# A change to a kernel

A Trainium2 kernel in Tile for eight cores. Each change is traced through the code before it is run; then its result is given, and at the end why.

## The inputs

From the reference program:

~~~python
D_MODEL = 2048
BATCH = 1
SEQ = 256
DEPTH = 1
CHUNK = 64
EPS = 1e-6
M_WIDTH = D_MODEL // 2
M_HEADS = 4
M_HEAD_DIM = M_WIDTH // M_HEADS
CONV_WIDTH = 4
S_WIDTH = D_MODEL // 4
S_GROUP = 16
S_GROUPS = S_WIDTH // S_GROUP
S_STATE = 64
STEP_MIN = 1e-3
STEP_MAX = 1e-1
N_BRANCH = 2
IN_COLS = 2 * M_WIDTH + S_WIDTH + N_BRANCH * D_MODEL
FFN_HIDDEN = ((-(-8 * D_MODEL // 3) + 255) // 256) * 256
kernel_name = 'hybrid_mlstm_s5_gated_block'
_first_inputs = setup_float32
_narrow_inputs = setup_float32
~~~

The reference program's inputs, by name, type and shape, before any split over the cores:

~~~text
x: bfloat16 [1, 256, 2048]
norm_mix_g: bfloat16 [1, 2048]
w_in: bfloat16 [1, 2048, 6656]
conv_w: bfloat16 [1, 4, 1024]
conv_b: bfloat16 [1, 1024]
w_q: bfloat16 [1, 4, 256, 256]
w_k: bfloat16 [1, 4, 256, 256]
w_v: bfloat16 [1, 4, 256, 256]
w_if: bfloat16 [1, 3072, 8]
b_if: bfloat16 [1, 8]
mh_norm_g: bfloat16 [1, 1024]
skip: bfloat16 [1, 1024]
w_up_m: bfloat16 [1, 1024, 2048]
s5_a_re: bfloat16 [1, 32, 64]
s5_a_im: bfloat16 [1, 32, 64]
s5_log_step: bfloat16 [1, 32]
s5_b_re: bfloat16 [1, 32, 64, 16]
s5_b_im: bfloat16 [1, 32, 64, 16]
s5_c_re: bfloat16 [1, 32, 16, 64]
s5_c_im: bfloat16 [1, 32, 16, 64]
s5_d: bfloat16 [1, 512]
w_glu: bfloat16 [1, 512, 512]
b_glu: bfloat16 [1, 512]
w_up_s: bfloat16 [1, 512, 2048]
b_gate: bfloat16 [1, 4096]
w_out: bfloat16 [1, 2048, 2048]
norm_ffn_g: bfloat16 [1, 2048]
w_ffn_gate: bfloat16 [1, 2048, 5632]
w_ffn_up: bfloat16 [1, 2048, 5632]
w_ffn_down: bfloat16 [1, 5632, 2048]
norm_final_g: bfloat16 [2048]
~~~

## The kernel

This version passes the check below. Parts that the changes do not touch are left out, as marked.

~~~python
import math
import numpy as np
import ml_dtypes
import concourse.bass as bass
from concourse import mybir
from concourse.libnrt import PhysicalAddress, logical_to_physical_core_id
from concourse.replica_groups import get_dma_mask_from_physical
BF = mybir.dt.bfloat16
F32 = mybir.dt.float32
AF = mybir.ActivationFunctionType
OP = mybir.AluOpType
ALL8 = ("core_a", "core_b", "hbm")
HEAD = ("core_a", "core_b")
EPS = 1e-6
MAGIC = 12582912.0
def input_shard_spec():
    return {
        "conv_w": (None, None, HEAD),
        "conv_b": (None, HEAD),
        "w_q": (None, HEAD, None, None),
        "w_k": (None, HEAD, None, None),
        "w_v": (None, HEAD, None, None),
# ... lines 23 to 40 left out
def _consts():
    p = np.arange(128)
    ident = np.eye(128)
    ones = np.ones((128, 128))
    maskc = np.zeros((128, 2, 2, 64))
    for j in range(2):
        for q in range(2):
            g = 2 * j + q
            maskc[64 * q:64 * q + 64, 0, j, 16 * g:16 * g + 16] = 1
            maskc[64 * q:64 * q + 64, 1, j, 16 * g:16 * g + 16] = -1
    wide = np.zeros((128, 256))
    wide[p, 67 + 4 * (p % 16)] = 1
    selres = np.zeros((128, 2, 2, 128))
    for pp in range(128):
        r, q = pp // 16, pp % 16
        for tt in range(2):
            selres[pp, tt, r % 2, tt * 64 + 4 * q + r // 2] = 1
    selg = np.zeros((128, 128))
    for fc in range(4):
        selg[fc, fc::4] = 1
    mask0 = np.where(p[:, None] <= np.arange(256)[None, :], 1.0, 0.0)
    mask1 = np.where(p[:, None] <= np.arange(128)[None, :], 1.0, 0.0)
    cb = np.concatenate([ident, -ident, ones, maskc.reshape(128, 256), mask0, mask1,
                         wide, selres.reshape(128, 512), selg], axis=1)
    iota = np.broadcast_to(np.arange(256, dtype=np.float64), (128, 256))
    sel2 = (p[:, None] // 4 == p[None, :] // 4).astype(np.float64)
    cf = np.concatenate([iota, sel2], axis=1)
    pc = np.zeros((8, 128, 258))
    for c in range(8):
        h = c // 2
# ... lines 71 to 76 left out
def kernel(tc, ins, outs):
    nc = tc.nc
    out = outs[0]
    V, S, G, T, SP = nc.vector, nc.scalar, nc.gpsimd, nc.tensor, nc.sync
    ncb, ncf, npc = _consts()
    dcb = nc.inline_tensor(ncb, name="cb_tab")
    dcf = nc.inline_tensor(ncf, name="cf_tab")
    dpc = nc.inline_tensor(npc, name="pc_tab")
    pid = SP.partition_id()
    par = pid % 2
    hd = pid // 2
    SYNC = mybir.DependencyInfo(mybir.DependencyClass.Sync, mybir.DependencyReason.DATA)
# ... lines 89 to 95 left out
    ):
        places = {
            "xs": (pra, 0), "wx": (pra, 8), "xT": (pra, 16), "wg0": (pra, 24), "wg1": (pra, 32), "wop": (pra, 40), "wu": (pra, 44),
            "bu": (pra, 0), "y1": (pra, 2), "y2": (pra, 4), "zz": (pra, 6),
            "lf": (pra, 8), "Fc": (pra, 9), "av": (pra, 10), "Mx": (pra, 11), "e2": (pra, 12), "zt": (pra, 13), "om": (pra, 14), "skx": (pra, 15),
            "wfd0": (pra, 0), "wfd1": (pra, 4), "wfd2": (pra, 8), "wfd3": (pra, 12), "wfd4": (pra, 16), "wfd5": (pra, 20),
            "wf1": (pra, 24),
            "jk0": (prb_, 12), "jk1": (prb_, 14), "jk2": (prb_, 16), "jk3": (prb_, 18), "jk4": (prb_, 4), "jk5": (prb_, 6),
            "wglu": (prb_, 0), "wum": (prb_, 8), "wout": (prb_, 12),
            "hT": (prb_, 12), "db0": (prb_, 0), "db1": (prb_, 2), "db2": (prb_, 4), "db3": (prb_, 6), "gf": (prb_, 8), "db4": (prb_, 7), "jkf0": (prb_, 10), "jkf1": (prb_, 10), "zg0": (prb_, 16), "zg1": (prb_, 18),
            "ph": (prc, 0), "gt0": (prc, 0), "gt1": (prc, 2), "scm": (prb_, 4), "qa": (prb_, 6), "sky": (prb_, 7), "rd": (prc, 2),
        }
        def sb(shape, dt, name):
            if name in places:
                p, o = places[name]
                return p.tile(shape, dt, name=name, tag=name, offset=o * 1024)
            return pool.tile(shape, dt, name=name)
        def tp(shape, dt, tag):
            return tmp.tile(shape, dt, name=tag, tag=tag)
        cnt = [0]
        def ps(shape, dt=F32):
            cnt[0] += 1
            return psp.tile(shape, dt, name="ps%d" % cnt[0], tag="b")
        def ld(out, in_, eng=None, after=None):
            d = (eng or SP).dma_start(out=out, in_=in_)
            if after is not None:
                tc.add_manual_dep(d.ins, after.ins.name, SYNC, reason="order of loads")
            return d
        with tc.manual_schedule():
            rG = sb([64, 256], F32, "rG")
            rS = sb([64, 8, 256], BF, "rS")
            rM = sb([128, 8, 256], BF, "rM")
            rMg = [sb([128, 8, 256], BF, "rMg%d" % j) for j in range(2)]
            rX = [sb([128, 8, 256], BF, "rX%d" % j) for j in range(2)]
            rQ = sb([8, 256], F32, "rQ")
            rR = sb([128, 2, 256], BF, "rR")
            dparts = ((0, (0, 1)), (0, (2, 3)), (1, (0, 1)), (1, (2,)), (1, (3,)))
            rD = [sb([128, len(f), 512], BF, "rD%d" % j) for j, (_, f) in enumerate(dparts)]
            rE = sb([128, 8, 256], BF, "rE")
            rO = [sb([128, 8, 256], BF, "rO%d" % j) for j in range(2)]
            xs = sb([128, 2, 2048], BF, "xs")
            xv = ins["x"][0].rearrange("(tt p) d -> p tt d", p=128)
            cb = sb([128, 1920], BF, "cb")
            cf = sb([128, 384], F32, "cf")
            pc = sb([128, 258], F32, "pc")
            gmix = sb([128, 16], BF, "gmix")
# ... lines 142 to 146 left out
            s5d = sb([64, 1], BF, "s5d")
            sB = sb([128, 2, 2, 16], BF, "sB")
            sC = sb([64, 2, 64], BF, "sC")
            W = ins["w_in"][0].rearrange("(p k) c -> p k c", k=16)
            wx = sb([128, 16, 128], BF, "wx")
            wu = sb([128, 16, 64], BF, "wu")
            wop = sb([128, 16, 128], BF, "wop")
# ... lines 154 to 186 left out
            WIF = ins["w_if"][0]
# ... lines 188 to 201 left out
            def load_gate(b, i, after=None):
                return ld(wg[b][:, 8 * i:8 * i + 8, :], W[:, 8 * i:8 * i + 8, bass.ds(2560 + b * 2048 + pid * 256, 256)], after=after)
            load_gate(1, 0)
            wglu = sb([128, 4, 512], BF, "wglu")
            wum = sb([128, 8, 256], BF, "wum")
            wus = sb([128, 4, 256], BF, "wus")
            xo = sb([128, 2, 256], BF, "xo")
            g4 = sb([4, 512], BF, "g4")
            ident = cb[:, 0:128]
            negI = cb[:, 128:256]
            ones = cb[:, 256:384]
            maskc = cb[:, 384:640].rearrange("p (s j c) -> p s j c", s=2, j=2)
            mask = cb[:, 640:1024]
            wide = cb[:, 1024:1280]
            selres = cb[:, 1280:1792]
            selg = cb[:, 1792:1920]
            iota = cf[:, 0:256]
            sel2 = cf[:, 256:384]
            cc_cm = tc.collective(replica_groups=[list(range(8))],
                                  shared_outs=[t[:] for t in (rG, rS, rM, *rMg, *rX, rQ, rR, *rD, rE, *rO)], sems=18)
            with cc_cm as cc:
                sems = iter(cc.sems)
                def exch(dst, src, dst_tile, **kw):
                    sem = next(sems)
                    inc = cc.remote_dma_broadcast_einops(dst, src, remote_sem=sem, **kw)
                    cc.wait_inc(sem, inc, acquire=[dst_tile[:]])
                epst = sb([128, 1], F32, "epst")
                hpi = sb([128, 1], F32, "hpi")
                zero = sb([128, 1], F32, "zero")
                onec = sb([128, 1], F32, "onec")
                lne = sb([128, 1], F32, "lne")
                ones8 = sb([8, 128], F32, "ones8")
                wz = sb([128, 512], BF, "wz")
                xm = sb([128, 2, 260], BF, "xm")
                V.memset(wz[:], 0.0)
                pair = (V.partition_id() // 2) * 2
                for t, v in ((epst, EPS), (hpi, math.pi / 2), (zero, 0.0), (onec, 1.0), (lne, math.log(EPS)), (ones8, 1.0)):
                    V.memset(t[:], v)
                V.memset(xm[:, :, 0:4], 0.0)
                def warm(n):
                    pw_ = ps([128, 512])
                    for _ in range(n):
                        T.matmul(pw_[:, 0:256], lhsT=wz[:, 0:128], rhs=wz[:, 0:256], start=True, stop=True)
                warm(22)
                pcA = sb([128, 14], F32, "pcA")
                pcAb = sb([128, 8], BF, "pcAb")
# ... lines 248 to 268 left out
                def sumsq(eng, tt, slot, o, n):
                    jk = sb([128, 1024], BF, "jk%d" % jkn[0])
                    jkn[0] += 1
                    xa = xs[:, tt, o:o + n]
                    if eng is S:
                        S.activation(jk[:, 0:n], xa, AF.Square, accum_out=ss[:, tt, slot:slot + 1])
                    else:
                        V.scalar_tensor_tensor(out=jk[:, 0:n], in0=xa, scalar=1.0, in1=xa, op0=OP.mult, op1=OP.mult, accum_out=ss[:, tt, slot:slot + 1])
                def radd(tt):
                    V.tensor_reduce(out=sst[:, tt:tt + 1], in_=ss[:, tt, :], axis=mybir.AxisListType.X, op=OP.add)
                def rnorm(tt):
                    S.activation(r1[:, tt:tt + 1], sst[:, tt:tt + 1], AF.Ln, scale=1.0 / 2048, bias=epst[:])
                    S.activation(r1[:, tt:tt + 1], r1[:, tt:tt + 1], AF.Exp, scale=-0.5)
                def mkdg(tt):
                    V.tensor_scalar(out=dg[:, tt, :], in0=ident, scalar1=r1[:, tt:tt + 1], scalar2=None, op0=OP.mult)
                xsv = xs[:].rearrange("p tt (q k) -> p tt k q", k=16)
                ptb = {}
                def xpose(tt, b):
                    pt = ps([128, 4, 128])
                    for kk in range(4):
                        T.matmul(pt[:, kk, :], lhsT=xsv[:, tt, 4 * b + kk, :], rhs=dg[:, tt, :], start=True, stop=True)
                    ptb[tt, b] = pt
                def evac_dve(tt, b):
                    V.tensor_tensor(out=xT[:, 4 * b:4 * b + 4, tt * 128:tt * 128 + 128], in0=ptb[tt, b][:],
                                    in1=gmf[:, 4 * b:4 * b + 4].unsqueeze(2).to_broadcast([128, 4, 128]), op=OP.mult)
                def evac_act(tt, b):
                    for kk in range(4):
                        k = 4 * b + kk
                        S.activation(xT[:, k, tt * 128:tt * 128 + 128], ptb[tt, b][:, kk, :], AF.Copy, scale=gmf[:, k:k + 1])
# ... lines 298 to 344 left out
                V.reciprocal(l2[:], l2[:])
                def proj(dst, w, c0, cn, ks=range(16)):
                    for k in ks:
                        T.matmul(dst, lhsT=w[:, k, c0:c0 + cn], rhs=xT[:, k, :], start=(k == 0), stop=(k == 15))
# ... lines 349 to 355 left out
                uT = sb([64, 256], BF, "uT")
# ... lines 357 to 389 left out
                Z = sb([128, 2, 2, 64], BF, "Z")
# ... lines 391 to 402 left out
                for c in range(2):
                    pv = ps([128, 256])
                    for jj in range(4):
                        T.matmul(pv[:], lhsT=diag[:, 2 * jj + c, :], rhs=xm[:, c, 1 + jj:257 + jj], start=(jj == 0), stop=(jj == 3))
                    S.activation(xc[:, c, :], pv[:], AF.Silu, bias=pcA[:, 8 + c:9 + c])
                BT = sb([64, 2, 2, 128], BF, "BT")
                pz = ps([64, 2, 2, 128], BF)
                for j in range(2):
                    for ri in range(2):
                        T.transpose(pz[:, j, ri, :], Z[:, j, ri, :], ident)
                V.tensor_copy(BT[:], pz[:])
                CT = sb([128, 2, 2, 64], BF, "CT")
                pct = ps([128, 2, 64], BF)
                for ri in range(2):
                    T.transpose(pct[:, ri, :], sC2[:, ri, :, :].rearrange("p a b -> p (a b)"), ident[0:64, 0:64])
                V.tensor_tensor(out=CT[:, 0, :, :], in0=pct[:, 0, :].unsqueeze(1).to_broadcast([128, 2, 64]), in1=maskc[:, 0, :, :], op=OP.mult)
                V.tensor_tensor(out=CT[:, 1, :, :], in0=pct[:, 1, :].unsqueeze(1).to_broadcast([128, 2, 64]), in1=maskc[:, 1, :, :], op=OP.mult)
                wifs = sb([128, 4, 8], BF, "wifs")
                V.tensor_scalar(out=wifs[:], in0=wif[:, 0:4, :], scalar1=0.5, scalar2=None, op0=OP.mult)
                bif8 = sb([8, 1], F32, "bif8")
# ... lines 423 to 454 left out
                y1 = sb([128, 2, 2, 256], BF, "y1")
                y2 = sb([128, 2, 2, 256], BF, "y2")
# ... lines 457 to 470 left out
                WO = ins["w_out"][0].rearrange("(r j p) c -> p r j c", j=2, p=128)
# ... lines 472 to 475 left out
                to = sb([128, 256], F32, "to")
# ... lines 477 to 483 left out
                def zrot(j):
                    pr_ = ps([128, 2, 256])
                    T.matmul(pr_[:, 0, :], lhsT=ident, rhs=y1[:, j, 0, :], start=True, stop=False)
                    T.matmul(pr_[:, 0, :], lhsT=ident, rhs=y2[:, j, 1, :], start=False, stop=True)
                    T.matmul(pr_[:, 1, :], lhsT=ident, rhs=y1[:, j, 1, :], start=True, stop=False)
                    T.matmul(pr_[:, 1, :], lhsT=negI, rhs=y2[:, j, 0, :], start=False, stop=True)
                    pzr[j] = pr_
                zrot(0)
                zrot(1)
                pB = ps([128, 12], BF)
                T.transpose(pB[:], prB[:], ident[0:12, 0:12])
                pcB = sb([128, 12], F32, "pcB")
                pcH = sb([128, 12], F32, "pcH")
                V.tensor_copy(pcB[:], pB[:])
                V.tensor_scalar(out=pcH[:], in0=pcB[:], scalar1=0.5, scalar2=None, op0=OP.mult)
                s5f = sb([64, 1], F32, "s5f")
                V.tensor_copy(s5f[:], s5d[:])
                sk = sb([128, 2], F32, "sk")
                skx = sb([128, 256], F32, "skx")
                sky = sb([128, 256], F32, "sky")
                qa = sb([128, 256], F32, "qa")
                proj(po[:], wop, 0, 128, range(8, 16))
                pif = ps([128, 2, 256])
                for i in (1, 0):
                    T.matmul(pif[:, i, :], lhsT=pcg[:, 128 * i:128 * i + 128], rhs=gg[:], start=True, stop=True)
                psc = ps([128, 384])
                for e in range(2):
                    T.matmul(psc[:, 0:256], lhsT=kT[:, e, 0:128], rhs=qT[:, e, :], start=(e == 0), stop=(e == 1))
                for e in range(2):
# ... lines 513 to 518 left out
                def scan(j):
                    mb = mag[:, j:j + 1].to_broadcast([128, 256])
                    for ri in range(2):
                        V.tensor_tensor_scan(out=zz[:, j, ri, :], data0=mb, data1=pzr[j][:, ri, :], initial=0.0, op0=OP.mult, op1=OP.add)
# ... lines 523 to 528 left out
                G.tensor_tensor(out=y1[:, 0, :, :], in0=zz[:, 0, :, :], in1=csb[0], op=OP.mult)
                G.tensor_tensor(out=y2[:, 0, :, :], in0=zz[:, 0, :, :], in1=snb[0], op=OP.mult)
                G.tensor_tensor(out=y1[:, 0, 0, :], in0=y1[:, 0, 0, :], in1=y2[:, 0, 1, :], op=OP.subtract)
                G.tensor_tensor(out=y2[:, 0, 0, :], in0=y2[:, 0, 0, :], in1=y1[:, 0, 1, :], op=OP.add)
                scan(1)
                V.tensor_tensor(out=y1[:, 1, :, :], in0=zz[:, 1, :, :], in1=csb[1], op=OP.mult)
                V.tensor_tensor(out=y2[:, 1, :, :], in0=zz[:, 1, :, :], in1=snb[1], op=OP.mult)
                V.tensor_tensor(out=y1[:, 1, 0, :], in0=y1[:, 1, 0, :], in1=y2[:, 1, 1, :], op=OP.subtract)
                V.tensor_tensor(out=y2[:, 1, 0, :], in0=y2[:, 1, 0, :], in1=y1[:, 1, 1, :], op=OP.add)
                pgt = [ps([128, 2, 256]) for _ in range(2)]
                proj(pgt[1][:, 0, :], wg[1], 0, 128)
                py = ps([64, 256])
                for j in (1, 0):
                    T.matmul(py[:], lhsT=CT[:, 0, j, :], rhs=y1[:, j, 0, :], start=(j == 1), stop=False)
                    T.matmul(py[:], lhsT=CT[:, 1, j, :], rhs=y2[:, j, 0, :], start=False, stop=(j == 0))
                scm = sb([128, 384], F32, "scm")
                V.scalar_tensor_tensor(out=lf[:], in0=pif[:, 1, :], scalar=0.0, in1=lf[:], op0=OP.min, op1=OP.subtract)
                Fc = sb([128, 256], F32, "Fc")
                V.tensor_tensor_scan(out=Fc[:], data0=onec[:].to_broadcast([128, 256]), data1=lf[:], initial=0.0, op0=OP.mult, op1=OP.add)
                av = sb([128, 256], F32, "av")
                V.tensor_tensor(out=av[:], in0=pif[:, 0, :], in1=Fc[:], op=OP.subtract)
                ac = sb([128, 2], F32, "ac")
                for t in range(2):
# ... lines 552 to 557 left out
                dd0 = sb([128, 384], F32, "dd0")
                S.activation(dd0[:, 0:256], Mx[:], AF.Exp, scale=-1.0, bias=ac[:, 0:1])
                S.activation(dd0[:, 256:384], Mx[:, 128:256], AF.Exp, scale=-1.0, bias=ac[:, 1:2])
                e2 = sb([128, 256], F32, "e2")
                G.tensor_tensor(out=e2[:], in0=Fc[:], in1=Mx[:], op=OP.add)
                G.tensor_scalar(out=sk[:], in0=pc[:, 256:258], scalar1=pcB[:, 1:2], scalar2=None, op0=OP.mult)
                G.tensor_scalar(out=skx[:], in0=xc[:, 0, :], scalar1=sk[:, 0:1], scalar2=None, op0=OP.mult)
                G.tensor_scalar(out=sky[:], in0=xc[:, 1, :], scalar1=sk[:, 1:2], scalar2=None, op0=OP.mult)
                G.tensor_tensor(out=skx[:], in0=sky[:], in1=skx[:], op=OP.add)
                ys = sb([64, 256], F32, "ys")
                yw = sb([64, 256], F32, "yw")
                gs = sb([64, 256], BF, "gs")
                V.tensor_scalar(out=to[:], in0=po[:], scalar1=-40.0, scalar2=None, op0=OP.max)
                S.activation(to[:], to[:], AF.Exp, scale=-1.0)
                sc = sb([128, 384], BF, "sc")
                V.scalar_tensor_tensor(out=sc[:], in0=dd0[:], scalar=1.0, in1=scm[:], op0=OP.min, op1=OP.mult)
                V.scalar_tensor_tensor(out=ys[:], in0=uT[:], scalar=s5f[:], in1=py[:], op0=OP.mult, op1=OP.add)
                S.activation(yw[:], ys[:], AF.Square, scale=math.sqrt(0.044715))
                V.tensor_scalar(out=e2[:], in0=e2[:], scalar1=-27.0, scalar2=14.0, op0=OP.max, op1=OP.min)
                S.activation(e2[:], e2[:], AF.Exp, scale=-2.0, bias=lne[:])
                V.scalar_tensor_tensor(out=yw[:], in0=yw[:], scalar=1.0, in1=ys[:], op0=OP.add, op1=OP.mult)
                V.tensor_scalar(out=yw[:], in0=yw[:], scalar1=-26.0, scalar2=None, op0=OP.max)
                proj(pgt[1][:, 1, :], wg[1], 128, 128)
                pn = [ps([128, 256]) for _ in range(2)]
                pd = ps([128, 256])
                for dst, l0, l1 in ((pn[1], vs[:, 0, 128:256], vs[:, 1, 128:256]), (pn[0], vs[:, 0, 0:128], vs[:, 1, 0:128]), (pd, ones, ones)):
                    T.matmul(dst[:], lhsT=l0, rhs=sc[:, 0:256], start=True, stop=False)
                    T.matmul(dst[:, 128:256], lhsT=l1, rhs=sc[:, 256:384], start=False, stop=True)
                sq = sb([128, 2, 256], BF, "sq")
                zt = sb([128, 256], F32, "zt")
                S.activation(sq[:, 1, :], pn[1][:], AF.Square)
                S.activation(sq[:, 0, :], pn[0][:], AF.Square)
                S.activation(yw[:], yw[:], AF.Exp, scale=-1.5957691216)
                S.activation(to[:], to[:], AF.Ln, bias=1.0)
                S.activation(yw[:], yw[:], AF.Ln, bias=1.0)
                S.activation(zt[:], pd[:], AF.Square, scale=math.sqrt(EPS))
                S.activation(yw[:], yw[:], AF.Exp, scale=-1.0)
                S.activation(to[:], to[:], AF.Exp, scale=-1.0)
                G.tensor_tensor(out=skx[:], in0=to[:], in1=skx[:], op=OP.mult)
                V.tensor_tensor(out=zt[:], in0=zt[:], in1=e2[:], op=OP.max)
                i_gs = V.tensor_tensor(out=gs[:], in0=yw[:], in1=ys[:], op=OP.mult)
                exch(rS[:], gs[:], rS, repeat="R p f -> S p R f")
                proj(pgt[0][:, 0, :], wg[0], 0, 128, range(6))
                pss = ps([128, 256])
                for e in (1, 0):
                    T.matmul(pss[:], lhsT=ones, rhs=sq[:, e, :], start=(e == 1), stop=(e == 0))
                proj(pgt[0][:, 0, :], wg[0], 0, 128, range(6, 16))
                V.scalar_tensor_tensor(out=zt[:], in0=pss[:], scalar=1.0 / 256, in1=zt[:], op0=OP.mult, op1=OP.add)
                V.scalar_tensor_tensor(out=qa[:], in0=pn[0][:], scalar=pcB[:, 0:1], in1=to[:], op0=OP.mult, op1=OP.mult)
# ... lines 607 to 618 left out
                WG = ins["w_ffn_gate"][0].rearrange("(r j p) c -> p r j c", j=2, p=128)
                WU = ins["w_ffn_up"][0].rearrange("(r j p) c -> p r j c", j=2, p=128)
                wf = [None, None]
                def load_f(j, i, g, after=None):
                    if wf[j] is None:
                        wf[j] = sb([128, 8, 1408], BF, "wf%d" % j)
                    ld(wf[j][:, 2 * i:2 * i + 2, 704 * g:704 * g + 704], (WU if g else WG)[:, 2 * i:2 * i + 2, j, :], after=after)
# ... lines 626 to 631 left out
                def gate(c):
                    S.activation(gt[1][:, c, :], pgt[1][:, c, :], AF.Tanh, scale=0.5, bias=pcH[:, 4 + c:5 + c])
                    S.activation(gt[0][:, c, :], pgt[0][:, c, :], AF.Tanh, scale=0.5, bias=pcH[:, 2 + c:3 + c])
# ... lines 635 to 671 left out
                px = [ps([128, 256]) for _ in range(2)]
                def wo_mm(j, c, rs=range(8)):
                    for r in rs:
                        T.matmul(px[c][:], lhsT=wout[:, r, j, c * 128:c * 128 + 128], rhs=rMg[j][:, r, :],
                                 start=(j == 0 and r == 0), stop=(j == 1 and r == 7))
                wo_mm(0, 0)
                wo_mm(0, 1)
                wo_mm(1, 0)
                wo_mm(1, 1)
                x1 = sb([128, 2, 256], BF, "x1")
                x1q = sb([128, 2, 256], BF, "x1q")
                S.preload_act_table_set("natural_log_exp_and_others")
# ... lines 684 to 692 left out
                def ffn_mm(i, j, rs=range(8)):
                    if i == 5:
                        for r in rs:
                            T.matmul(pf[5][:], lhsT=wf[j][:, r, 640:768], rhs=rX[j][:, r, :], start=(j == 0 and r == 0), stop=(j == 1 and r == 7))
                        return
                    for gu, o in ((0, i * 128), (1, 768 + i * 128)):
                        for r in rs:
                            T.matmul(pf[i][:, gu, :], lhsT=wf[j][:, r, o:o + 128], rhs=rX[j][:, r, :],
                                     start=(j == 0 and r == 0 and gu == 0), stop=(j == 1 and r == 7 and gu == 1))
# ... lines 702 to 706 left out
                WD = ins["w_ffn_down"][0]
                wfd = []
                for i in range(6):
                    n = 128 if i < 5 else 64
                    t = sb([128, 2048], BF, "wfd%d" % i)
                    ld(t[0:n, :], WD[i * 128:i * 128 + n, :])
                    if i == 5:
                        ld(t[64:128, :], WD[576:640, :])
                    wfd.append(t)
                ld(cb[:, 1024:1920], dcb[:, 1024:1920])
                ld(g4[:], ins["norm_final_g"][:].rearrange("(f c) -> f c", f=4))
                ld(cf[:, 256:384], dcf[:, 256:384])
                warm(8)
                for rr in range(4):
                    for i in (5, 0, 1, 2, 3, 4):
                        ffn_mm(i, 0, (2 * rr, 2 * rr + 1))
                    if rr == 0:
                        pq2 = ps([128, 256])
                        for c in range(2):
                            T.matmul(pq2[:], lhsT=ones, rhs=x1q[:, c, :], start=(c == 0), stop=(c == 1))
                        q1 = sb([1, 256], F32, "q1")
                        V.tensor_copy(q1[:], pq2[0:1, :])
                        exch(rQ[:].rearrange_multi_partition("(r o) t -> r o t", o=1), q1[:], rQ, repeat="R o t -> S R o t")
                        pxr = ps([128, 2, 256], BF)
                        for tt in range(2):
                            for c in range(2):
                                T.transpose(pxr[:, tt, c * 128:c * 128 + 128], x1[:, c, tt * 128:tt * 128 + 128], ident)
                        xr = sb([128, 2, 256], BF, "xr")
                        i_xr = V.tensor_copy(xr[:], pxr[:])
                        exch(rR[:].rearrange_multi_partition("(r q) tt f -> r q tt f", q=16), xr[:], rR,
                             rearrange="R (S q) tt f -> S R q tt f")
                pr2 = ps([128, 256])
                T.matmul(pr2[:], lhsT=ones8[:], rhs=rQ[:], start=True, stop=True)
                S.activation(r2[:], pr2[:], AF.Ln, scale=1.0 / 2048, bias=epst[:])
                S.activation(r2[:], r2[:], AF.Exp, scale=-0.5)
                S.preload_act_table_set("silu_and_others")
                hT = sb([128, 6, 256], BF, "hT")
                G.memset(hT[64:128, 5, :], 0.0)
                ga = sb([128, 6, 256], BF, "ga")
                ub = sb([128, 6, 256], BF, "ub")
# ... lines 747 to 749 left out
                for i in (5, 0, 1, 2, 3, 4):
# ... lines 751 to 764 left out
                    if i == 4:
                        V.tensor_tensor(out=hT[0:64, 5, :], in0=ga[0:64, 5, :], in1=ub[0:64, 5, :], op=OP.mult)
                S.preload_act_table_set("natural_log_exp_and_others")
                srv = selres.rearrange("p (tt h m) -> p tt h m", tt=2, h=2)
                ov = out[0].rearrange("(tt r q) (fc j f) -> j tt q fc r f", tt=2, r=8, fc=4, j=2)
                pz2, s3, zg, r3, sqs = {}, {}, {}, {}, {}
                cols = [slice(256 * h, 256 * h + 256) for h in range(2)]
                pgf = ps([64, 512])
                gf = sb([64, 512], F32, "gf")
                T.matmul(pgf[:], lhsT=selg[0:4, 0:64], rhs=g4[:], start=True, stop=True)
                dbs, pds = {}, {}
                def down_mm(part, k, js=range(6)):
                    tt, fcs = dparts[part]
                    if part not in dbs:
                        dbs[part] = sb([128, len(fcs), 512], BF, "db%d" % part)
                    if (part, k) not in pds:
                        pds[part, k] = [ps([128, 256]) for _ in range(2)] if part == 4 else [ps([128, 512])]
                    w = 512 // len(pds[part, k])
                    for h, pdn in enumerate(pds[part, k]):
                        for i in js:
                            o = fcs[k] * 512 + h * w
                            T.matmul(pdn[:], lhsT=hT[:, i, tt * 128:tt * 128 + 128], rhs=wfd[i][:, o:o + w], start=(i == 0), stop=(i == 5))
                def down_out(part, k):
                    db, pd_ = dbs[part], pds[part, k]
                    if part == 4:
                        S.activation(db[:, k, cols[0]], pd_[0][:], AF.Copy)
                        r = V.tensor_copy(db[:, k, cols[1]], pd_[1][:])
                    elif k == 0:
                        r = V.tensor_copy(db[:, k, :], pd_[0][:])
                    else:
                        r = S.activation(db[:, k, :], pd_[0][:], AF.Copy)
                    if k == len(dparts[part][1]) - 1:
                        exch(rD[part][:].rearrange_multi_partition("(r q) k f -> r q k f", q=16), db[:], rD[part],
                             rearrange="R (S q) k f -> S R q k f")
                    return r
                def gather(tt, fcs):
                    if tt not in pz2:
                        pz2[tt] = [ps([64, 256]) for _ in range(2)]
                        for h in range(2):
                            T.matmul(pz2[tt][h][:], lhsT=srv[:, 0, h, 0:64], rhs=rR[:, tt, :], start=True, stop=False)
                    for part, (t, fs) in enumerate(dparts):
                        for k, fc in enumerate(fs):
                            if t == tt and fc in fcs:
                                for h in range(2):
                                    T.matmul(pz2[tt][h][:], lhsT=wide[:, 67 - fc:131 - fc], rhs=rD[part][:, k, cols[h]], start=False, stop=(fc == 3))
                def stats(tt):
                    s3[tt] = sb([64, 2], F32, "s3%d" % tt)
                    jkf = sb([64, 512], F32, "jkf%d" % tt)
                    zg[tt] = sb([64, 512], F32, "zg%d" % tt)
                    for h in range(2):
                        S.activation(jkf[:, cols[h]], pz2[tt][h][:], AF.Square, accum_out=s3[tt][:, h:h + 1])
                        V.tensor_tensor(out=zg[tt][:, cols[1 - h]], in0=pz2[tt][1 - h][:], in1=gf[:, cols[1 - h]], op=OP.mult)
                def scale(tt):
                    ps3 = ps([64, 1])
                    for h in range(2):
                        T.matmul(ps3[:], lhsT=sel2[0:64, 0:64], rhs=s3[tt][:, h:h + 1], start=(h == 0), stop=(h == 1))
                    r3[tt] = sb([64, 1], F32, "r3%d" % tt)
                    S.activation(r3[tt][:], ps3[:], AF.Ln, scale=1.0 / 2048, bias=epst[0:64, :])
                    S.activation(r3[tt][:], r3[tt][:], AF.Exp, scale=-0.5)
                ob = [sb([128, 256], BF, "ob%d" % j) for j in range(2)]
                def emit(tt):
                    V.tensor_scalar(out=ob[tt][0:64, :], in0=zg[tt][:, cols[0]], scalar1=r3[tt][:], scalar2=None, op0=OP.mult)
                    S.activation(ob[tt][64:128, :], zg[tt][:, cols[1]], AF.Copy, scale=r3[tt][:])
                def store(eng, tt, j):
                    return eng.dma_start(out=ov[j, tt].rearrange("q fc r f -> (q fc) r f"), in_=rO[tt][64 * j:64 * j + 64, :, :])
                for js in (range(4), range(4, 6)):
                    for k in range(2):
                        down_mm(0, k, js)
                for k in range(2):
                    down_out(0, k)
                V.tensor_copy(gf[:], pgf[:])
                for k in range(2):
                    down_mm(1, k)
                    down_out(1, k)
# ... lines 839 to 853 left out
                for j in range(2):
                    st = store(SP, 0, j)
                    tc.add_manual_dep(st.ins, i_db.ins.name, SYNC, reason="order of stores")
                gather(1, (0, 1, 2, 3))
                stats(1)
                scale(1)
                emit(1)
                rsem = [next(sems) for _ in range(2)]
                for arm in tc.SwitchCoreId([mybir.EngineType.Pool], n=512):
                    first = arm.logical - arm.logical % 8
                    to_phys = logical_to_physical_core_id(first, arm.node_id_4)
                    pa = PhysicalAddress.from_phys(to_phys, node_id=arm.node_id_4)
                    for j in range(2):
                        hs = slice(64 * j, 64 * j + 64)
                        cc.remote_dma(rO[1][hs, arm.logical % 8, :], ob[1][hs, :], remote_sem=rsem[j], pid=pa.pnc, routing_id=pa.rid,
                                      dma_engine_mask=get_dma_mask_from_physical(arm.pa.phys, to_phys))
                    if arm.logical == first:
                        total = sum(get_dma_mask_from_physical(logical_to_physical_core_id(first + r, arm.node_id_4), to_phys).bit_count() for r in range(8))
                        for j in range(2):
                            cc.wait_inc(rsem[j], total, acquire=[rO[1][64 * j:64 * j + 64, :, :]])
                store(SP, 1, 0)
                store(S, 1, 1)
~~~

## The check

Each version is built for the chip and then run in the instruction-level simulator with its race detector on. The run must end, and the outputs must be finite and agree with the reference within bounds. A version can fail by a data race, a semaphore race, a deadlock, NaN or inf, wrong values, a read of memory that it has not written, or a refusal by the build. The simulator fills memory that was never written with NaN and refuses most reads of bytes that still belong to an earlier tile. Tile gives a tile its slot at its first write; tiles of one tag take their slots in the order in which the code first writes them, while other ready work may be reordered; a deadlock over slots is found when the kernel is built.

## Change 1, to the kernel above

~~~diff
--- before.py
+++ after.py
@@ -55,13 +55,10 @@
         r, q = pp // 16, pp % 16
         for tt in range(2):
             selres[pp, tt, r % 2, tt * 64 + 4 * q + r // 2] = 1
-    selg = np.zeros((128, 128))
-    for fc in range(4):
-        selg[fc, fc::4] = 1
     mask0 = np.where(p[:, None] <= np.arange(256)[None, :], 1.0, 0.0)
     mask1 = np.where(p[:, None] <= np.arange(128)[None, :], 1.0, 0.0)
     cb = np.concatenate([ident, -ident, ones, maskc.reshape(128, 256), mask0, mask1,
-                         wide, selres.reshape(128, 512), selg], axis=1)
+                         wide, selres.reshape(128, 512)], axis=1)
     iota = np.broadcast_to(np.arange(256, dtype=np.float64), (128, 256))
     sel2 = (p[:, None] // 4 == p[None, :] // 4).astype(np.float64)
     cf = np.concatenate([iota, sel2], axis=1)
@@ -102,7 +99,7 @@
             "wf1": (pra, 24),
             "jk0": (prb_, 12), "jk1": (prb_, 14), "jk2": (prb_, 16), "jk3": (prb_, 18), "jk4": (prb_, 4), "jk5": (prb_, 6),
             "wglu": (prb_, 0), "wum": (prb_, 8), "wout": (prb_, 12),
-            "hT": (prb_, 12), "db0": (prb_, 0), "db1": (prb_, 2), "db2": (prb_, 4), "db3": (prb_, 6), "gf": (prb_, 8), "db4": (prb_, 7), "jkf0": (prb_, 10), "jkf1": (prb_, 10), "zg0": (prb_, 16), "zg1": (prb_, 18),
+            "hT": (prb_, 12), "db0": (prb_, 0), "db1": (prb_, 2), "db2": (prb_, 4), "db3": (prb_, 6), "gfx": (prb_, 8), "db4": (prb_, 7), "jkf0": (prb_, 10), "jkf1": (prb_, 10), "zg0": (prb_, 16), "zg1": (prb_, 18),
             "ph": (prc, 0), "gt0": (prc, 0), "gt1": (prc, 2), "scm": (prb_, 4), "qa": (prb_, 6), "sky": (prb_, 7), "rd": (prc, 2),
         }
         def sb(shape, dt, name):
@@ -127,7 +124,7 @@
             rM = sb([128, 8, 256], BF, "rM")
             rMg = [sb([128, 8, 256], BF, "rMg%d" % j) for j in range(2)]
             rX = [sb([128, 8, 256], BF, "rX%d" % j) for j in range(2)]
-            rQ = sb([8, 256], F32, "rQ")
+            rQ = sb([8, 2, 256], BF, "rQ")
             rR = sb([128, 2, 256], BF, "rR")
             dparts = ((0, (0, 1)), (0, (2, 3)), (1, (0, 1)), (1, (2,)), (1, (3,)))
             rD = [sb([128, len(f), 512], BF, "rD%d" % j) for j, (_, f) in enumerate(dparts)]
@@ -135,7 +132,7 @@
             rO = [sb([128, 8, 256], BF, "rO%d" % j) for j in range(2)]
             xs = sb([128, 2, 2048], BF, "xs")
             xv = ins["x"][0].rearrange("(tt p) d -> p tt d", p=128)
-            cb = sb([128, 1920], BF, "cb")
+            cb = sb([128, 1792], BF, "cb")
             cf = sb([128, 384], F32, "cf")
             pc = sb([128, 258], F32, "pc")
             gmix = sb([128, 16], BF, "gmix")
@@ -206,7 +203,6 @@
             wum = sb([128, 8, 256], BF, "wum")
             wus = sb([128, 4, 256], BF, "wus")
             xo = sb([128, 2, 256], BF, "xo")
-            g4 = sb([4, 512], BF, "g4")
             ident = cb[:, 0:128]
             negI = cb[:, 128:256]
             ones = cb[:, 256:384]
@@ -214,11 +210,10 @@
             mask = cb[:, 640:1024]
             wide = cb[:, 1024:1280]
             selres = cb[:, 1280:1792]
-            selg = cb[:, 1792:1920]
             iota = cf[:, 0:256]
             sel2 = cf[:, 256:384]
             cc_cm = tc.collective(replica_groups=[list(range(8))],
-                                  shared_outs=[t[:] for t in (rG, rS, rM, *rMg, *rX, rQ, rR, *rD, rE, *rO)], sems=18)
+                                  shared_outs=[t[:] for t in (rG, rS, rM, *rMg, *rX, rQ, rR, *rD, rE, *rO)], sems=20)
             with cc_cm as cc:
                 sems = iter(cc.sems)
                 def exch(dst, src, dst_tile, **kw):
@@ -230,12 +225,11 @@
                 zero = sb([128, 1], F32, "zero")
                 onec = sb([128, 1], F32, "onec")
                 lne = sb([128, 1], F32, "lne")
-                ones8 = sb([8, 128], F32, "ones8")
                 wz = sb([128, 512], BF, "wz")
                 xm = sb([128, 2, 260], BF, "xm")
                 V.memset(wz[:], 0.0)
                 pair = (V.partition_id() // 2) * 2
-                for t, v in ((epst, EPS), (hpi, math.pi / 2), (zero, 0.0), (onec, 1.0), (lne, math.log(EPS)), (ones8, 1.0)):
+                for t, v in ((epst, EPS), (hpi, math.pi / 2), (zero, 0.0), (onec, 1.0), (lne, math.log(EPS))):
                     V.memset(t[:], v)
                 V.memset(xm[:, :, 0:4], 0.0)
                 def warm(n):
@@ -411,12 +405,12 @@
                     for ri in range(2):
                         T.transpose(pz[:, j, ri, :], Z[:, j, ri, :], ident)
                 V.tensor_copy(BT[:], pz[:])
-                CT = sb([128, 2, 2, 64], BF, "CT")
+                CT = sb([128, 3, 2, 64], BF, "CT")
                 pct = ps([128, 2, 64], BF)
                 for ri in range(2):
                     T.transpose(pct[:, ri, :], sC2[:, ri, :, :].rearrange("p a b -> p (a b)"), ident[0:64, 0:64])
-                V.tensor_tensor(out=CT[:, 0, :, :], in0=pct[:, 0, :].unsqueeze(1).to_broadcast([128, 2, 64]), in1=maskc[:, 0, :, :], op=OP.mult)
-                V.tensor_tensor(out=CT[:, 1, :, :], in0=pct[:, 1, :].unsqueeze(1).to_broadcast([128, 2, 64]), in1=maskc[:, 1, :, :], op=OP.mult)
+                V.tensor_tensor(out=CT[:, 0:2, :, :], in0=pct[:, 0, :].unsqueeze(1).unsqueeze(1).to_broadcast([128, 2, 2, 64]), in1=maskc, op=OP.mult)
+                V.tensor_tensor(out=CT[:, 2, :, :], in0=pct[:, 1, :].unsqueeze(1).to_broadcast([128, 2, 64]), in1=maskc[:, 1, :, :], op=OP.mult)
                 wifs = sb([128, 4, 8], BF, "wifs")
                 V.tensor_scalar(out=wifs[:], in0=wif[:, 0:4, :], scalar1=0.5, scalar2=None, op0=OP.mult)
                 bif8 = sb([8, 1], F32, "bif8")
@@ -494,18 +488,18 @@
                 T.transpose(pB[:], prB[:], ident[0:12, 0:12])
                 pcB = sb([128, 12], F32, "pcB")
                 pcH = sb([128, 12], F32, "pcH")
-                V.tensor_copy(pcB[:], pB[:])
-                V.tensor_scalar(out=pcH[:], in0=pcB[:], scalar1=0.5, scalar2=None, op0=OP.mult)
+                S.activation(pcB[:], pB[:], AF.Copy)
+                G.tensor_scalar(out=pcH[:], in0=pcB[:], scalar1=0.5, scalar2=None, op0=OP.mult)
                 s5f = sb([64, 1], F32, "s5f")
-                V.tensor_copy(s5f[:], s5d[:])
+                G.tensor_copy(s5f[:], s5d[:])
                 sk = sb([128, 2], F32, "sk")
                 skx = sb([128, 256], F32, "skx")
                 sky = sb([128, 256], F32, "sky")
                 qa = sb([128, 256], F32, "qa")
-                proj(po[:], wop, 0, 128, range(8, 16))
                 pif = ps([128, 2, 256])
                 for i in (1, 0):
                     T.matmul(pif[:, i, :], lhsT=pcg[:, 128 * i:128 * i + 128], rhs=gg[:], start=True, stop=True)
+                proj(po[:], wop, 0, 128, range(8, 16))
                 psc = ps([128, 384])
                 for e in range(2):
                     T.matmul(psc[:, 0:256], lhsT=kT[:, e, 0:128], rhs=qT[:, e, :], start=(e == 0), stop=(e == 1))
@@ -533,14 +527,15 @@
                 scan(1)
                 V.tensor_tensor(out=y1[:, 1, :, :], in0=zz[:, 1, :, :], in1=csb[1], op=OP.mult)
                 V.tensor_tensor(out=y2[:, 1, :, :], in0=zz[:, 1, :, :], in1=snb[1], op=OP.mult)
-                V.tensor_tensor(out=y1[:, 1, 0, :], in0=y1[:, 1, 0, :], in1=y2[:, 1, 1, :], op=OP.subtract)
-                V.tensor_tensor(out=y2[:, 1, 0, :], in0=y2[:, 1, 0, :], in1=y1[:, 1, 1, :], op=OP.add)
                 pgt = [ps([128, 2, 256]) for _ in range(2)]
                 proj(pgt[1][:, 0, :], wg[1], 0, 128)
                 py = ps([64, 256])
-                for j in (1, 0):
-                    T.matmul(py[:], lhsT=CT[:, 0, j, :], rhs=y1[:, j, 0, :], start=(j == 1), stop=False)
-                    T.matmul(py[:], lhsT=CT[:, 1, j, :], rhs=y2[:, j, 0, :], start=False, stop=(j == 0))
+                T.matmul(py[:], lhsT=CT[:, 0, 1, :], rhs=y1[:, 1, 0, :], start=True, stop=False)
+                T.matmul(py[:], lhsT=CT[:, 1, 1, :], rhs=y2[:, 1, 1, :], start=False, stop=False)
+                T.matmul(py[:], lhsT=CT[:, 2, 1, :], rhs=y2[:, 1, 0, :], start=False, stop=False)
+                T.matmul(py[:], lhsT=CT[:, 2, 1, :], rhs=y1[:, 1, 1, :], start=False, stop=False)
+                T.matmul(py[:], lhsT=CT[:, 0, 0, :], rhs=y1[:, 0, 0, :], start=False, stop=False)
+                T.matmul(py[:], lhsT=CT[:, 2, 0, :], rhs=y2[:, 0, 0, :], start=False, stop=True)
                 scm = sb([128, 384], F32, "scm")
                 V.scalar_tensor_tensor(out=lf[:], in0=pif[:, 1, :], scalar=0.0, in1=lf[:], op0=OP.min, op1=OP.subtract)
                 Fc = sb([128, 256], F32, "Fc")
@@ -560,6 +555,7 @@
                 S.activation(dd0[:, 256:384], Mx[:, 128:256], AF.Exp, scale=-1.0, bias=ac[:, 1:2])
                 e2 = sb([128, 256], F32, "e2")
                 G.tensor_tensor(out=e2[:], in0=Fc[:], in1=Mx[:], op=OP.add)
+                G.tensor_scalar(out=e2[:], in0=e2[:], scalar1=-27.0, scalar2=14.0, op0=OP.max, op1=OP.min)
                 G.tensor_scalar(out=sk[:], in0=pc[:, 256:258], scalar1=pcB[:, 1:2], scalar2=None, op0=OP.mult)
                 G.tensor_scalar(out=skx[:], in0=xc[:, 0, :], scalar1=sk[:, 0:1], scalar2=None, op0=OP.mult)
                 G.tensor_scalar(out=sky[:], in0=xc[:, 1, :], scalar1=sk[:, 1:2], scalar2=None, op0=OP.mult)
@@ -567,16 +563,14 @@
                 ys = sb([64, 256], F32, "ys")
                 yw = sb([64, 256], F32, "yw")
                 gs = sb([64, 256], BF, "gs")
-                V.tensor_scalar(out=to[:], in0=po[:], scalar1=-40.0, scalar2=None, op0=OP.max)
-                S.activation(to[:], to[:], AF.Exp, scale=-1.0)
+                V.scalar_tensor_tensor(out=ys[:], in0=uT[:], scalar=s5f[:], in1=py[:], op0=OP.mult, op1=OP.add)
+                S.activation(yw[:], ys[:], AF.Square, scale=math.sqrt(0.044715))
+                S.activation(e2[:], e2[:], AF.Exp, scale=-2.0, bias=lne[:])
                 sc = sb([128, 384], BF, "sc")
                 V.scalar_tensor_tensor(out=sc[:], in0=dd0[:], scalar=1.0, in1=scm[:], op0=OP.min, op1=OP.mult)
-                V.scalar_tensor_tensor(out=ys[:], in0=uT[:], scalar=s5f[:], in1=py[:], op0=OP.mult, op1=OP.add)
-                S.activation(yw[:], ys[:], AF.Square, scale=math.sqrt(0.044715))
-                V.tensor_scalar(out=e2[:], in0=e2[:], scalar1=-27.0, scalar2=14.0, op0=OP.max, op1=OP.min)
-                S.activation(e2[:], e2[:], AF.Exp, scale=-2.0, bias=lne[:])
                 V.scalar_tensor_tensor(out=yw[:], in0=yw[:], scalar=1.0, in1=ys[:], op0=OP.add, op1=OP.mult)
                 V.tensor_scalar(out=yw[:], in0=yw[:], scalar1=-26.0, scalar2=None, op0=OP.max)
+                V.tensor_scalar(out=to[:], in0=po[:], scalar1=-40.0, scalar2=None, op0=OP.max)
                 proj(pgt[1][:, 1, :], wg[1], 128, 128)
                 pn = [ps([128, 256]) for _ in range(2)]
                 pd = ps([128, 256])
@@ -585,17 +579,18 @@
                     T.matmul(dst[:, 128:256], lhsT=l1, rhs=sc[:, 256:384], start=False, stop=True)
                 sq = sb([128, 2, 256], BF, "sq")
                 zt = sb([128, 256], F32, "zt")
+                S.activation(yw[:], yw[:], AF.Exp, scale=-1.5957691216)
                 S.activation(sq[:, 1, :], pn[1][:], AF.Square)
                 S.activation(sq[:, 0, :], pn[0][:], AF.Square)
-                S.activation(yw[:], yw[:], AF.Exp, scale=-1.5957691216)
+                S.activation(yw[:], yw[:], AF.Ln, bias=1.0)
+                S.activation(to[:], to[:], AF.Exp, scale=-1.0)
+                S.activation(yw[:], yw[:], AF.Exp, scale=-1.0)
                 S.activation(to[:], to[:], AF.Ln, bias=1.0)
-                S.activation(yw[:], yw[:], AF.Ln, bias=1.0)
                 S.activation(zt[:], pd[:], AF.Square, scale=math.sqrt(EPS))
-                S.activation(yw[:], yw[:], AF.Exp, scale=-1.0)
                 S.activation(to[:], to[:], AF.Exp, scale=-1.0)
                 G.tensor_tensor(out=skx[:], in0=to[:], in1=skx[:], op=OP.mult)
+                i_gs = V.tensor_tensor(out=gs[:], in0=yw[:], in1=ys[:], op=OP.mult)
                 V.tensor_tensor(out=zt[:], in0=zt[:], in1=e2[:], op=OP.max)
-                i_gs = V.tensor_tensor(out=gs[:], in0=yw[:], in1=ys[:], op=OP.mult)
                 exch(rS[:], gs[:], rS, repeat="R p f -> S p R f")
                 proj(pgt[0][:, 0, :], wg[0], 0, 128, range(6))
                 pss = ps([128, 256])
@@ -675,8 +670,9 @@
                         T.matmul(px[c][:], lhsT=wout[:, r, j, c * 128:c * 128 + 128], rhs=rMg[j][:, r, :],
                                  start=(j == 0 and r == 0), stop=(j == 1 and r == 7))
                 wo_mm(0, 0)
-                wo_mm(0, 1)
+                wo_mm(0, 1, range(4))
                 wo_mm(1, 0)
+                wo_mm(0, 1, range(4, 8))
                 wo_mm(1, 1)
                 x1 = sb([128, 2, 256], BF, "x1")
                 x1q = sb([128, 2, 256], BF, "x1q")
@@ -713,10 +709,17 @@
                     if i == 5:
                         ld(t[64:128, :], WD[576:640, :])
                     wfd.append(t)
-                ld(cb[:, 1024:1920], dcb[:, 1024:1920])
-                ld(g4[:], ins["norm_final_g"][:].rearrange("(f c) -> f c", f=4))
+                ld(cb[:, 1024:1792], dcb[:, 1024:1792])
+                gf = sb([64, 512], BF, "gf")
+                gfv = ins["norm_final_g"][:].rearrange("(f c) -> f c", f=4)
+                for q in range(16):
+                    ld(gf[4 * q:4 * q + 4, :], gfv)
                 ld(cf[:, 256:384], dcf[:, 256:384])
-                warm(8)
+                pxr = ps([128, 2, 256], BF)
+                warm(6)
+                for c in range(2):
+                    for tt in range(2):
+                        T.transpose(pxr[:, tt, c * 128:c * 128 + 128], x1[:, c, tt * 128:tt * 128 + 128], ident)
                 for rr in range(4):
                     for i in (5, 0, 1, 2, 3, 4):
                         ffn_mm(i, 0, (2 * rr, 2 * rr + 1))
@@ -724,19 +727,17 @@
                         pq2 = ps([128, 256])
                         for c in range(2):
                             T.matmul(pq2[:], lhsT=ones, rhs=x1q[:, c, :], start=(c == 0), stop=(c == 1))
-                        q1 = sb([1, 256], F32, "q1")
-                        V.tensor_copy(q1[:], pq2[0:1, :])
-                        exch(rQ[:].rearrange_multi_partition("(r o) t -> r o t", o=1), q1[:], rQ, repeat="R o t -> S R o t")
-                        pxr = ps([128, 2, 256], BF)
-                        for tt in range(2):
-                            for c in range(2):
-                                T.transpose(pxr[:, tt, c * 128:c * 128 + 128], x1[:, c, tt * 128:tt * 128 + 128], ident)
+                        q1 = sb([1, 2, 256], BF, "q1")
+                        V.tensor_copy(q1[:, 0, :], pq2[0:1, :])
+                        V.tensor_tensor(out=q1[:, 1, :], in0=pq2[0:1, :], in1=q1[:, 0, :], op=OP.subtract)
+                        exch(rQ[:].rearrange_multi_partition("(r o) i t -> r o i t", o=1), q1[:], rQ, repeat="R o i t -> S R o i t")
                         xr = sb([128, 2, 256], BF, "xr")
                         i_xr = V.tensor_copy(xr[:], pxr[:])
                         exch(rR[:].rearrange_multi_partition("(r q) tt f -> r q tt f", q=16), xr[:], rR,
                              rearrange="R (S q) tt f -> S R q tt f")
                 pr2 = ps([128, 256])
-                T.matmul(pr2[:], lhsT=ones8[:], rhs=rQ[:], start=True, stop=True)
+                for i in range(2):
+                    T.matmul(pr2[:], lhsT=ones[0:8, :], rhs=rQ[:, i, :], start=(i == 0), stop=(i == 1))
                 S.activation(r2[:], pr2[:], AF.Ln, scale=1.0 / 2048, bias=epst[:])
                 S.activation(r2[:], r2[:], AF.Exp, scale=-0.5)
                 S.preload_act_table_set("silu_and_others")
@@ -769,9 +770,6 @@
                 ov = out[0].rearrange("(tt r q) (fc j f) -> j tt q fc r f", tt=2, r=8, fc=4, j=2)
                 pz2, s3, zg, r3, sqs = {}, {}, {}, {}, {}
                 cols = [slice(256 * h, 256 * h + 256) for h in range(2)]
-                pgf = ps([64, 512])
-                gf = sb([64, 512], F32, "gf")
-                T.matmul(pgf[:], lhsT=selg[0:4, 0:64], rhs=g4[:], start=True, stop=True)
                 dbs, pds = {}, {}
                 def down_mm(part, k, js=range(6)):
                     tt, fcs = dparts[part]
@@ -811,9 +809,11 @@
                     s3[tt] = sb([64, 2], F32, "s3%d" % tt)
                     jkf = sb([64, 512], F32, "jkf%d" % tt)
                     zg[tt] = sb([64, 512], F32, "zg%d" % tt)
-                    for h in range(2):
-                        S.activation(jkf[:, cols[h]], pz2[tt][h][:], AF.Square, accum_out=s3[tt][:, h:h + 1])
-                        V.tensor_tensor(out=zg[tt][:, cols[1 - h]], in0=pz2[tt][1 - h][:], in1=gf[:, cols[1 - h]], op=OP.mult)
+                    S.activation(jkf[:, cols[0]], pz2[tt][0][:], AF.Square, accum_out=s3[tt][:, 0:1])
+                    V.tensor_copy(zg[tt][:, cols[1]], pz2[tt][1][:])
+                    V.scalar_tensor_tensor(out=jkf[:, cols[1]], in0=zg[tt][:, cols[1]], scalar=1.0, in1=zg[tt][:, cols[1]], op0=OP.mult, op1=OP.mult, accum_out=s3[tt][:, 1:2])
+                    V.tensor_tensor(out=zg[tt][:, cols[1]], in0=zg[tt][:, cols[1]], in1=gf[:, cols[1]], op=OP.mult)
+                    V.tensor_tensor(out=zg[tt][:, cols[0]], in0=pz2[tt][0][:], in1=gf[:, cols[0]], op=OP.mult)
                 def scale(tt):
                     ps3 = ps([64, 1])
                     for h in range(2):
@@ -832,7 +832,6 @@
                         down_mm(0, k, js)
                 for k in range(2):
                     down_out(0, k)
-                V.tensor_copy(gf[:], pgf[:])
                 for k in range(2):
                     down_mm(1, k)
                     down_out(1, k)
@@ -858,18 +857,19 @@
                 stats(1)
                 scale(1)
                 emit(1)
-                rsem = [next(sems) for _ in range(2)]
+                rsem = [next(sems) for _ in range(4)]
+                quarters = [slice(32 * j, 32 * j + 32) for j in range(4)]
                 for arm in tc.SwitchCoreId([mybir.EngineType.Pool], n=512):
                     first = arm.logical - arm.logical % 8
                     to_phys = logical_to_physical_core_id(first, arm.node_id_4)
                     pa = PhysicalAddress.from_phys(to_phys, node_id=arm.node_id_4)
-                    for j in range(2):
-                        hs = slice(64 * j, 64 * j + 64)
-                        cc.remote_dma(rO[1][hs, arm.logical % 8, :], ob[1][hs, :], remote_sem=rsem[j], pid=pa.pnc, routing_id=pa.rid,
+                    for j in range(4):
+                        cc.remote_dma(rO[1][quarters[j], arm.logical % 8, :], ob[1][quarters[j], :], remote_sem=rsem[j], pid=pa.pnc, routing_id=pa.rid,
                                       dma_engine_mask=get_dma_mask_from_physical(arm.pa.phys, to_phys))
                     if arm.logical == first:
                         total = sum(get_dma_mask_from_physical(logical_to_physical_core_id(first + r, arm.node_id_4), to_phys).bit_count() for r in range(8))
-                        for j in range(2):
-                            cc.wait_inc(rsem[j], total, acquire=[rO[1][64 * j:64 * j + 64, :, :]])
-                store(SP, 1, 0)
-                store(S, 1, 1)
+                        for j in range(4):
+                            cc.wait_inc(rsem[j], total, acquire=[rO[1][quarters[j], :, :]])
+                for j in range(4):
+                    dst = ov[j // 2, 1].rearrange("q fc r f -> (q fc) r f")[32 * (j % 2):32 * (j % 2) + 32]
+                    (SP if j % 2 == 0 else S).dma_start(out=dst, in_=rO[1][quarters[j], :, :])
~~~

### Trace

1. The hunks in order.
- `_consts`: `selg` leaves the table.
- `places`: key `"gf"` becomes `"gfx"`.
- `rQ`: [8,256] F32 becomes [8,2,256] BF. `cb` is 1792 wide; `g4`, `ones8` and the `selg` view go.
- `sems` 18 becomes 20.
- `CT` has 3 planes, filled by two V products.
- `pcB`, `pcH`, `s5f` move from V to S, G, G. The second half of `po` goes behind `pif`.
- The j=1 combines on V go; `py` takes six matmuls.
- The e2 clamp goes to G. The V and S order around `ys`, `yw`, `to` changes.
- `wo_mm(0, 1)` is split.
- The late `cb` load shrinks; `gf` arrives by 16 DMAs. `pxr` is written before the `ffn_mm` loop.
- `q1` is a high and low pair; `pr2` takes two matmuls.
- `pgf` and its copy go; `stats` is rewritten.
- `ob[1]` is sent and stored in quarters, with four semaphores.

2. Does the table still match its width? The columns are 128·3 + 256 + 256 + 128 + 256 + 512 = 1792, equal to the new `cb` and to the late load `1024:1792`. `wide` at 1024 and `selres` at 1280 keep their places. The first load of `cb` is in left-out lines. Printed uses of `selg`, `g4` and `ones8` are all removed.

3. Does `gf` hold the same rows? Before, `selg[fc, fc::4] = 1` made row p equal to g4 row p%4. Now q=0 fills rows 0..3, q=7 rows 28..31, q=15 rows 60..63, each with f=0..3. All 64 rows are written with row p%4. The name is not in `places`, so `gf` comes from `pool` with 1024 bytes per partition and overlaps no placed tile. In `pool`, cb frees 256, `g4` 1024 and `ones8` 512, while `CT` adds 256 and `gf` 1024: net 512 bytes less. `q1` and `rQ` keep 1024 bytes each.

4. Is `CT` right? `maskc` plane 0 is +1 and plane 1 is -1. `CT[:, 0:2]` is therefore +Re and -Re; `CT[:, 2]` is -Im, the old plane 1. The broadcast from [128,1,1,64] matches `maskc` [128,2,2,64], and only `pct` is in PSUM. The old j=1 sum was Re·(y1₀ − y2₁) − Im·(y2₀ + y1₁). The new matmuls give +Re·y1₀, −Re·y2₁, −Im·y2₀, −Im·y1₁, the same sum. For j=0, G still combines, and planes 0 and 2 are used. `start=True` is on the first only and `stop=True` on the last, one group in one tile. Fewer bf16 roundings result, so the values stay close.

5. Are the moved small operations legal? `pB` is PSUM and is read by S, which may; `pcH`, `s5f` and the e2 clamp are on G with SBUF operands only. The Trainium skill's PSUM page bars GpSimd from PSUM, and none of these touches it. G reads `pcB` after S writes it, a dependency that Tile tracks. Copy appears in every activation table set.

6. Do the reordered chains keep their meaning? `to`: V max from `po`, S Exp(-1), Ln(+1), Exp(-1), then G multiplies `skx`. `yw`: Square, V add and multiply, V max, Exp, Ln, Exp, then `gs`. `e2`: G add, G clamp, S Exp, then V max into `zt`. Each link still precedes its reader in the code.

7. Can the later read of `po` starve a PSUM slot? The read `in0=po[:]` is still before the first writes of `pn` and `pd`. Ahead of it on V stand `ys` (needs `py`), `sc` (needs `dd0`, `scm`) and two `yw` steps (need S Square). None needs `pn`. S ahead of Square needs only `dd0`; Exp on e2 needs G, whose `sky` and `skx` work follows the clamp. No cycle forms. `pif` before the second half of `po` adds no live tile: `po` was opened earlier (`range(8, 16)` continues it).

8. Does `wo_mm` still accumulate correctly? `px[1]` gets j=0 r=0..3 (start at r=0), later r=4..7, then j=1 r=0..7 with stop at 7. `px[0]` runs j=1 between. The two are separate tiles in separate banks, so neither `start` clears the other.

9. Does the early `pxr` exhaust the banks? First writes run: the `warm` tile, `pxr`, `pf[5]`, `pf[0..4]`, `pq2`. The warm tile has no reader, so its slot returns after its sixth matmul. Live until `i_xr`: `pxr` 1 + `pf` 6 + `pq2` 1 = 8, which fits eight banks. `px` is drained in making `x1`, which the transposes require. The old order also reached 8, except that `pq2` could be gone before `pxr`. The room is exact; the allocation of `pf` and the pool's size are in left-out lines, and the printed lines show no ninth tile. `pr2` comes after both readers. The transposes wait on `x1`, which does not depend on `rX`, so no PE wait closes a loop.

10. Does the split norm sum keep its precision? `q1[:, 0, :]` is the bf16 rounding; `q1[:, 1, :]` is the fp32 PSUM value minus it. V reads one PSUM tensor there and one SBUF tensor, both from partition 0. The patterns gain the same axis `i` on both sides: destination `r o i t`, source `R o i t`. `ones[0:8, :]` and `rQ[:, i, :]` are both bf16 on 8 partitions, and the two matmuls sum high and low for all eight cores in fp32. `ones` was in use long before.

11. Is `stats` ordered? S squares `pz2[tt][0]` into `s3[:, 0:1]`. V copies `pz2[tt][1]` to `zg` columns 256:512, squares it before the gain with `accum_out` into `s3[:, 1:2]`, then multiplies by `gf` in place. So the sum is over ungained values, as before. V then reads `pz2[tt][0]`, the bank that S reads. The Trainium skill's PSUM page says that reads by two engines of one bank and quadrant collide too; Tile serializes same-bank pairs of engines, which closes this. Both halves of `zg` are written before `emit`. `jkf0` and `jkf1` share an offset as before, with Tile's release between.

12. Do the quarters agree? `rsem` takes 4 instead of 2, so 18 + 2 = 20 matches `sems=20`. For j=0, 1, 3 the partitions are 0..31, 32..63, 96..127, sent on `rsem[j]` and awaited for the same `total`: mask bits per transfer, summed over eight senders, one transfer each per semaphore. 32 rows divide by 16 engines. The stores map j=1 to `ov[0, 1]` rows 32..63 and j=3 to `ov[1, 1]` rows 32..63; row 64h + 4q + fc agrees with `emit`. `(q fc)` merges, since 4·512 = 2048. Each store reads exactly its acquired quarter, so a store of quarter 0 cannot run on quarter 1's increments.

13. No fault was found. The riskiest new access is the early `pxr` tile, which stays live through six `pf` banks and `pq2`; `i_xr = V.tensor_copy(xr[:], pxr[:])` before `pr2` closes it with exactly eight banks. The forecast is a pass, with the left-out PSUM allocations as the remaining doubt.

Verdict before the run: it passes the check (chance of passing: 82 in 100).

### Result

The version passed the check.

## Why change 1 passed

A near version was refused by the build:

~~~text
ValueError: I-559 (InstTensorCopy): ins[0], tensor 'ps28_555', is in PSUM, which the Pool engine (nc.gpsimd) cannot read or write, and the compiler refuses it. Issue this instruction on nc.vector or nc.scalar, or give it a tensor in SBUF
~~~

From that version to this one:

~~~diff
--- before.py
+++ after.py
@@ -489,5 +489,5 @@
                 pcB = sb([128, 12], F32, "pcB")
                 pcH = sb([128, 12], F32, "pcH")
-                G.tensor_copy(pcB[:], pB[:])
+                S.activation(pcB[:], pB[:], AF.Copy)
                 G.tensor_scalar(out=pcH[:], in0=pcB[:], scalar1=0.5, scalar2=None, op0=OP.mult)
                 s5f = sb([64, 1], F32, "s5f")
~~~

The easiest place to break was the move of small work off VectorE. The near version issued `G.tensor_copy(pcB[:], pB[:])`. `pB` comes from `ps([128, 12], BF)`, a PSUM tile written by `T.transpose`, and G is `nc.gpsimd`. The message refuses an InstTensorCopy whose `ins[0]`, `'ps28_555'`, is in PSUM, which Pool cannot read or write. It does not name `pB`, but that line is the only one that differs between the two versions, so the match is near certain.

The deciding rule is in the message and in the Trainium skill's PSUM page: GpSimd has no PSUM access. ScalarE may read PSUM in any dtype, so `S.activation(pcB[:], pB[:], AF.Copy)` is legal and brings the values to SBUF as F32. The moves that stay on G then touch SBUF only: `pcH` reads `pcB`, `s5f` reads `s5d`, and the clamp works on `e2`. Tile orders G's read of `pcB` behind S's write.

The other risky edits hold too. `rsem` takes four semaphores, `sems=20` supplies two more, and each quarter is acquired on its own semaphore, so every later store waits for its own total. The run was in the simulator; on a chip: not run.

The trace in hindsight. Step 5 decided it: "`pB` is PSUM and is read by S, which may", and G's new operands are in SBUF.

Step 7 has one false phrase: "S ahead of Square needs only `dd0`". The two activations there write `dd0`; they read `Mx` and `ac`. Neither depends on `pn` or `pd`, so the conclusion that no cycle forms stands.

Recounted and right: 1792 columns, 512 bytes less in `pool`, 18 + 2 = 20 semaphores, 64 rows of `gf`.

Step 9's exact eight banks rested on left-out lines for `pf` and the size of `psp`. The pass settles that the build found no slot deadlock, not that the count is eight. Step 2 left the first load of `cb` open; the pass shows no unwritten read.

To carry over. When small copies and scalings move from VectorE to GpSimd, check the memory of each operand: one that comes from a PSUM pool must first be read by VectorE or ScalarE into SBUF.
